# A change to a kernel

A Trainium2 kernel in raw Bass. Each change is traced through the code before it is run; then its result is given, and at the end why.

## The inputs

From the reference program:

~~~python
D_MODEL = 1024
BATCH = 1
SEQ = 256
DEPTH = 2
HEAD_DIM = 64
SB_HEADS = 8
FOX_HEADS = 8
DSA_HEADS = 8
DSA_KV_HEADS = 2
DSA_GROUP = DSA_HEADS // DSA_KV_HEADS
IDX_HEADS = 4
IDX_DIM = 64
BRANCH_WIDTH = SB_HEADS * HEAD_DIM
N_BRANCH = 3
D_FF = 4 * D_MODEL
ROPE_THETA = 500000.0
ROT_DIM = HEAD_DIM // 4
Q_BLOCK = 128
TOPK_MAX = 256
NORM_EPS = 1e-6
COL_SIZES = (
    SB_HEADS * HEAD_DIM, SB_HEADS * HEAD_DIM, SB_HEADS * HEAD_DIM,
    FOX_HEADS * HEAD_DIM, FOX_HEADS * HEAD_DIM, FOX_HEADS * HEAD_DIM,
    FOX_HEADS,
    DSA_HEADS * HEAD_DIM, DSA_KV_HEADS * HEAD_DIM, DSA_KV_HEADS * HEAD_DIM,
    IDX_HEADS * IDX_DIM, IDX_DIM, IDX_HEADS,
    N_BRANCH * D_MODEL,
)
COL_TOTAL = sum(COL_SIZES)
COL_SPLITS = tuple(sum(COL_SIZES[:i + 1]) for i in range(len(COL_SIZES) - 1))
N_MIXERS = 2
N_EVEN = (DEPTH + 1) // 2
N_ODD = DEPTH // 2
ALPHA = (2.0 * DEPTH) ** 0.25
BETA_INIT = (8.0 * DEPTH) ** -0.25
LN_EPS = 1e-5
GDN_K_HEADS = 4
GDN_V_HEADS = 8
def setup_inputs(seed=0):
    out = dict(first_inputs(seed))
    for name, value in second_inputs(seed + 1).items():
        if name != "x":
            out[name + "_2"] = value
    return out
def setup_inputs(seed=0):
    import zlib
    import numpy as np
    out = dict(_drawn_inputs(seed))
    spreads = {}
    factors = {'a_norm_w_2': 8.0, 'b_b_in_2': 4.734, 'b_sinks_2': 8.0, 'rel_bias_2': 2.714}
    for name, (base, spread) in spreads.items():
        noise = np.random.default_rng([zlib.crc32(name.encode()), seed]).standard_normal(out[name].shape)
        drawn = base * np.exp(spread * noise) if base else spread * noise
        out[name] = jnp.asarray(drawn.astype(out[name].dtype))
    for name, factor in factors.items():
        out[name] = (out[name] * factor).astype(out[name].dtype)
    return out
~~~

## The kernel

This version passes the check below. Parts that the changes do not touch are left out, as marked.

~~~python
from contextlib import ExitStack, contextmanager
import numpy as np
import concourse.bass as bass
from concourse import mybir
F32 = mybir.dt.float32
F32R = mybir.dt.float32r
I32 = mybir.dt.int32
U32 = mybir.dt.uint32
ALU = mybir.AluOpType
ACT = mybir.ActivationFunctionType
AX_X = mybir.AxisListType.X
P = 128
T = 256
NT = T // P
# ... lines 15 to 18 left out
BW = 512
# ... lines 20 to 56 left out
def constants():
# ... lines 58 to 85 left out
    return np.concatenate([np.asarray(a, np.float32) for a in parts.values()], 1).copy(), at
CONSTS, CONST_AT = constants()
class Core:
# ... lines 89 to 94 left out
        self.banks = [ctx.enter_context(nc.psum_tensor(f"bank{i}", [P, BANK], F32)) for i in range(8)]
# ... lines 96 to 102 left out
    def weight_ring(self):
        with self.nc.sbuf_tensor("upper_ring", [P, SLOTS - KEPT, SLOT], F32) as ring, \
                self.nc.sbuf_tensor("x_high", [P, KC, T], F32R) as high, self.nc.sbuf_tensor("x_low", [P, KC, T], F32R) as low:
            self.upper_ring, self.xh, self.xl = ring[:], high[:], low[:]
# ... lines 107 to 134 left out
    def first_unit(self, name, given=None):
        with ExitStack() as memory:
            high, low = given or (memory.enter_context(self.nc.sbuf_tensor(f"{name}_{part}", [P, UNIT], F32R, side="right"))[:]
# ... lines 138 to 141 left out
    def second_unit(self, name):
        with ExitStack() as memory:
            for part, buffers in (("high1", self.high), ("low1", self.low)):
                buffers.append(memory.enter_context(
# ... lines 146 to 148 left out
    def unit(self, buffers, u, raw, halves):
        _, k, cols = raw.shape
        place = buffers[0][:, u % 2 * UNIT // 2:] if halves else buffers[u % 2]
        return place[:, 0:k * cols].rearrange("p (k n) -> p k n", k=k)
# ... lines 153 to 170 left out
class Weights:
    def __init__(self, core, tag, slots, plan, following=None, first_slot=0):
        self.core, self.slots, self.plan, self.following, self.first_slot = core, slots, plan, following, first_slot
        self.landed = [core.sem(f"{tag}_landed{i}") for i in range(slots)]
        self.tile_used = core.sem(f"{tag}_tile_used")
    def tile(self, n, chunks, cols):
        return self.core.slot((self.first_slot + n) % self.slots)[:, 0:chunks * cols].rearrange("p (c n) -> p c n", c=chunks)
    def load(self, sp, n):
        chunks, parts = self.plan[n]
        cols = sum(a.shape[2] for a in parts)
        at = 0
        for i, a in enumerate(parts):
            w = a.shape[2]
            dma = sp.dma_start(self.tile(n, chunks, cols)[:, :, at:at + w], a)
            at += w
            dma.then_inc(self.landed[n % self.slots], 16)
    def fill(self, sp, first=0, last=None):
# ... lines 188 to 194 left out
    def load_behind(self, sp, n):
# ... lines 196 to 198 left out
        elif self.following is not None:
            self.following.load(sp, n - len(self.plan))
    def wait(self, pe, n):
        before = sum(len(self.plan[i][1]) for i in range(n % self.slots, n + 1, self.slots))
        pe.wait_ge(self.landed[n % self.slots], 16 * before)
def rows(a, chunks):
    return a.rearrange("(p k) n -> p k n", k=chunks)
def rows_by_chunk(a):
    return a.rearrange("(k p) n -> p k n", p=P)
def tidy(core, sems, last=None):
# ... lines 209 to 230 left out
class Affine:
# ... lines 232 to 249 left out
    def wait(self, eng, name):
        eng.wait_ge(self.fetched, self.there[name])
# ... lines 252 to 254 left out
class Lead:
    def __init__(self, core, w, tile, raw, halves, there=None):
        self.core, self.w, self.tile, self.raw, self.halves, self.there = core, w, tile, raw, halves, there
    def high(self, act, u):
        if self.there is None:
            self.w.wait(act, self.tile)
        else:
            act.wait_ge(self.there, 16)
        return act.copy(self.core.unit(self.core.high, u, self.raw(u), self.halves), self.raw(u))
def mlp_lead(core, w, first):
    return Lead(core, w, first, lambda u: w.tile(first, KC, BW)[:, :, u * 2 * P:(u + 1) * 2 * P], False)
def projection_lead(core, w, first, there=None):
# ... lines 267 to 272 left out
class Turned:
    def __init__(self, core, tag, banks):
        self.core, self.banks = core, banks
# ... lines 276 to 294 left out
    def high(self, act, b):
        act.wait_ge(self.turned, b + 1)
        act.copy(self.part(self.core.xh, b), self.banks[b][:]).then_inc(self.x_high, 1)
    def low(self, dve, b):
        dve.wait_ge(self.x_high, b + 1)
        dve.tensor_tensor(self.part(self.core.xl, b), self.banks[b][:], self.part(self.core.xh, b), ALU.subtract)\
           .then_inc(self.x_low, 1)
    def keep(self, eng, b):
        eng.wait_ge(self.turned, b + 1)
        copy(eng, self.core, self.part(self.core.xT, b), self.banks[b][:]).then_inc(self.kept(), 1)
    def wait_high(self, pe, c):
        pe.wait_ge(self.x_high, c // 2 + 1)
    def wait_low(self, pe, c):
        pe.wait_ge(self.x_low, c // 2 + 1)
class Norm(Turned):
    BY_HALVES, BY_TOKENS = ((0, 0), (1, 0), (0, 1), (1, 1)), ((0, 0), (0, 1), (1, 0), (1, 1))
    def __init__(self, core, tag, eps, row, banks, dst=None, shifted=False, alpha=None, following=None, order=BY_HALVES,
                 early=True, centered=None):
# ... lines 313 to 364 left out
    def gain(self, eng, t, half):
        cols = slice(half * BANK, (half + 1) * BANK)
        return eng.tensor_tensor(self.core.flat_xT()[:, t, cols], self.half(t, half), self.core.affine.rows[:, 0, cols],
                                 ALU.mult)
    def gains(self, pool, added=True):
        if not self.shifted:
            self.core.affine.wait(pool, self.row)
# ... lines 372 to 379 left out
    def last_rows(self, dve):
        self.core.affine.wait(dve, self.row)
# ... lines 382 to 394 left out
    def last_sums(self, dve, ready, bank):
# ... lines 396 to 403 left out
        for t, half in self.order:
# ... lines 405 to 408 left out
            if (t, half) == (0, 1):
                if self.shifted:
                    self.moments(dve, 0, done)
                    self.core.affine.wait(dve, self.row)
# ... lines 413 to 474 left out
class Start:
    def __init__(self, core, a, w):
        self.core, self.a, self.w = core, a, w
        self.s = {n: core.sem(f"start_{n}") for n in ("x0", "x1", "ident", "consts", "first_columns", "warm")}
    def load(self, sp):
        core, s = self.core, self.s
# ... lines 481 to 484 left out
        chunks, parts = self.w.plan[0]
        tile, cols = self.w.tile(0, chunks, BW), 2 * P
# ... lines 487 to 492 left out
def first_norm_part(core, start, norm, lead, small_loads):
# ... lines 494 to 499 left out
    def pool_program(pool):
        pool.memset(norm.warm, 1.0).then_inc(s["warm"], 1)
        core.affine.wait(pool, norm.row)
        pool.wait_ge(s["x1"], 16)
        norm.gain(pool, 1, 0).then_inc(norm.s["gained"], 1)
    def pe_program(pe):
        pe.wait_ge(s["ident"], 16)
        norm.turn_rows(pe)
    def act_program(act):
        act.wait_ge(s["warm"], 1)
        act.activation(norm.warm, norm.warm, ACT.Sqrt)
        for t in range(NT):
            act.wait_ge(s[f"x{t}"], 16)
            for half in range(2):
                norm.squares(act, t, half, core.banks[4 + 2 * half + t][:])
            norm.root(act, t)
        act.wait_ge(norm.s["step"], 3)
        act.mul(norm.dst[:, 0, :], core.flat_xT()[:, 0, :], norm.views["rstd"][:, 0, :]).then_inc(norm.s["normed0"], 1)
        for u in range(2):
            lead.high(act, u).then_inc(norm.s["led"], 1)
    def dve_program(dve):
        dve.wait_ge(s["x0"], 16)
        core.affine.wait(dve, norm.row)
        for half in range(2):
            norm.step(norm.gain(dve, 0, half))
        norm.first_part(dve, 0)
        assert norm.invert(dve, 0) == 3
        norm.first_part(dve, 1)
        dve.wait_ge(s["x1"], 16)
        norm.step(norm.gain(dve, 1, 1))
        dve.wait_ge(norm.s["step"], norm.invert(dve, 1))
        dve.wait_ge(norm.s["gained"], 1)
        dve.tensor_scalar(norm.dst[:, 1, :], core.flat_xT()[:, 1, :], norm.views["rstd"][:, 1, :], None, ALU.mult)\
           .then_inc(norm.s["normed1"], 1)
    return Part(sync_program, pool_program, pe_program, act_program, dve_program)
class Part:
    def __init__(self, sync, pool, pe, act, dve):
        self.sync, self.pool, self.pe, self.act, self.dve = sync, pool, pe, act, dve
def run(core, part):
    with core.nc.Block() as block:
        @block.sync
        def _(sp):
            part.sync(sp)
        @block.gpsimd
        def _(pool):
            part.pool(pool)
        @block.tensor
        def _(pe):
            part.pe(pe)
        @block.scalar
        def _(act):
            part.act(act)
        @block.vector
        def _(dve):
            part.dve(dve)
def run_all(core, *parts):
    with core.nc.Block() as block:
        @block.sync
        def _(sp):
            for part in parts:
                part.sync(sp)
        @block.gpsimd
        def _(pool):
            for part in parts:
                part.pool(pool)
        @block.tensor
        def _(pe):
            for part in parts:
                part.pe(pe)
        @block.scalar
        def _(act):
            for part in parts:
                part.act(act)
        @block.vector
        def _(dve):
            for part in parts:
                part.dve(dve)
def output_part(core, tag, w, first, norm, lead=None, before=None, behind=None, beside=None, ahead=None, route=None,
                after=None):
    nc = core.nc
    s = {n: core.sem(f"{tag}_{n}") for n in ("weight_high", "weight_low", "unit_used", "first_sum")}
    x = Turned(core, tag, core.banks[4:8])
    half_k = KC // 2
    UNITS_HERE = 4
    def raw(u):
# ... lines 585 to 590 stand in the diff
        for n in range(2):
            sp.wait_ge(s["weight_low"], 2 * (n + 1))
            sp.sem_inc(w.tile_used, 1)
            (behind or w.load_behind)(sp, first + n)
        norm.fetch(sp)
        if after is not None:
            after(sp)
    def pool_program(pool):
        if beside is not None:
            beside(pool)
        norm.gains(pool)
    def act_program(act):
        for u in range(UNITS_HERE):
            if u % 2 == 0:
# ... lines 605 to 611 stand in the diff
            if ahead is not None and u in (1, 2):
                ahead.high(act, u - 1)
        if route is None:
            norm.behind(act, s["unit_used"], UNITS_HERE, lead, lambda t, half: core.banks[2 * half + t][:])
        else:
# ... lines 617 to 644 stand in the diff
        else:
# ... lines 646 to 652 stand in the diff
                for b in range(4):
                    x.low(dve, b)
            if ahead is not None and u in (1, 2):
                ahead.low(dve, u - 1)
        norm.last_sums(dve, {(0, 0): (s["unit_used"], 2), (0, 1): (s["first_sum"], 1), (1, 1): (s["unit_used"], UNITS_HERE)},
                       lambda t, half: core.banks[2 * half + t][:])
        if route is not None:
            route.dve(dve)
    return Part(sync_program, pool_program, pe_program, act_program, dve_program)
def add_to_x(dve, xs, more, alpha):
    if alpha is None:
        return dve.tensor_tensor(xs, more, xs, ALU.add)
    return dve.scalar_tensor_tensor(out=xs, in0=xs, scalar=alpha, in1=more, op0=ALU.mult, op1=ALU.add)
def pair(core, n):
    return core.banks[2 * (n % 2)], core.banks[2 * (n % 2) + 1]
def split_projection_part(core, tag, w, jobs, x=None, first_bank=0, before=None, beside=None, angles=None, side=None,
                          joined=False):
    nc = core.nc
    s = {n: core.sem(f"{tag}_{n}") for n in ("weight_high", "weight_low", "unit_used", "act_stored", "dve_stored")}
    units = []
    for n, (tile, form, cols, store) in enumerate(jobs):
        units += [(n, part) for part in (range(4) if cols == BW else [None, 0, 1] if form == "KV" else [None])]
    split = [u for u, (n, part) in enumerate(units) if part is not None]
    first_unit = [min(u for u, (m, part) in enumerate(units) if m == n) for n in range(len(jobs))]
    last_unit = [max(u for u, (m, part) in enumerate(units) if m == n) for n in range(len(jobs))]
    half_k = KC // 2
    lead = 2 if x is not None else 0
    def banks_of(n):
        return core.banks[first_bank + 2 * (n % 2)], core.banks[first_bank + 2 * (n % 2) + 1]
    def stored_after(n, half):
        tile, form, cols, store = jobs[n]
        return last_unit[n] - 2 if form == "T" and half == 0 and cols == BW else last_unit[n]
    def raw(u):
        n, part = units[u]
        tile, form, cols, store = jobs[n]
        wt = w.tile(tile, KC, cols)
        if form != "N":
            return wt[:, :, part * P:(part + 1) * P]
        h, k = divmod(part, 2)
        return wt[:, half_k * k:half_k * (k + 1), h * 2 * P:(h + 1) * 2 * P]
    def unit(buffers, u):
        return core.unit(buffers, split.index(u), raw(u), True)
    def x_waits(pe, c, low):
        if x is not None and c % 2 == 0:
            if low:
                x.wait_low(pe, c)
            else:
                x.wait_high(pe, c)
    def sync_program(sp):
        if before is not None:
            before(sp)
        for n, (tile, form, cols, store) in enumerate(jobs):
            u = last_unit[n]
            if u in split:
                sp.wait_ge(s["weight_low"], split.index(u) + 1)
            else:
                sp.wait_ge(s["unit_used"], u + 1)
            sp.sem_inc(w.tile_used, 1)
            if side is None or n < side.LOADS:
                w.load_behind(sp, tile)
            if side is not None and n == 0:
                side.store(sp)
    def pool_program(pool):
        if beside is not None:
            beside(pool)
    def pe_program(pe):
        for u, (n, part) in enumerate(units):
            tile, form, cols, store = jobs[n]
            if side is not None:
                side.pe(pe, u)
            banks = banks_of(n)
            if n >= 2 and u == first_unit[n]:
                pe.wait_ge(s["act_stored"], n - 1)
                pe.wait_ge(s["dve_stored"], n - 1)
            if part is None:
                w.wait(pe, tile)
                if x is not None:
                    pe.wait_ge(x.kept(), 4)
                wt = w.tile(tile, KC, cols)
                for t in range(NT):
# ... lines 733 to 739 left out
            if m >= lead:
                pe.wait_ge(s["weight_high"], m - lead + 1)
            elif joined:
# ... lines 743 to 746 left out
            if form != "N":
                for j, (buffers, x_low) in enumerate(passes):
                    if buffers is core.low:
                        pe.wait_ge(s["weight_low"], m + 1)
                    for c in range(KC):
                        if u == 0 and buffers is core.high:
                            x_waits(pe, c, x_low)
                        mm = pe.matmul(banks[part // 2][:, (part % 2) * T:(part % 2 + 1) * T],
                                       unit(buffers, u)[:, c, :], (core.xl if x_low else core.xh)[:, c, :],
                                       start=(j == 0 and c == 0), stop=(j == 2 and c == KC - 1))
            else:
                h, k = divmod(part, 2)
                for t in range(NT):
                    for j, (buffers, x_low) in enumerate(passes):
                        if j == 2 and t == 0:
                            pe.wait_ge(s["weight_low"], m + 1)
                        for c in range(half_k):
                            mm = pe.matmul(banks[t][:, h * 2 * P:(h + 1) * 2 * P],
                                           (core.xl if x_low else core.xh)[:, half_k * k + c, t * P:(t + 1) * P],
                                           unit(buffers, u)[:, c, :], start=(k == 0 and j == 0 and c == 0),
                                           stop=(k == 1 and j == 2 and c == half_k - 1))
# ... lines 768 to 773 left out
    def act_program(act):
# ... lines 775 to 777 left out
        for u in range(len(units) + 2):
            stores(act, 0, u, "act_stored")
            if u in split and split.index(u) >= lead:
                m = split.index(u)
                if m == lead or units[u][1] == 0:
                    w.wait(act, jobs[units[u][0]][0])
                if m >= 2:
                    act.wait_ge(s["unit_used"], split[m - 2] + 1)
                act.copy(unit(core.high, u), raw(u)).then_inc(s["weight_high"], 1)
# ... lines 787 to 792 left out
    def dve_program(dve):
        for u in range(len(units) + 2):
            stores(dve, 1, u, "dve_stored")
            if u in split:
                m = split.index(u)
                if m >= lead:
                    dve.wait_ge(s["weight_high"], m - lead + 1)
                elif joined:
                    x.wait_led(dve, m)
                dve.tensor_tensor(unit(core.low, u), raw(u), unit(core.high, u), ALU.subtract)\
                   .then_inc(s["weight_low"], 1)
# ... lines 804 to 812 left out
    part, _ = split_projection_part(core, *args, joined=first is not None, **kinds)
# ... lines 814 to 817 left out
def copy(eng, core, out, in_):
    return eng.copy(out, in_) if eng is core.nc.scalar else eng.tensor_copy(out, in_)
# ... lines 820 to 823 left out
def keep_T(core, dst, factor=None):
    def store(eng, half, bank):
        out = dst[:, 2 * half:2 * half + 2, :]
        in_ = bank[:].rearrange("p (a b) -> p a b", a=2)
        return copy(eng, core, out, in_) if factor is None else scaled(eng, core, out, in_, factor)
    return store
def keep_N(core, dst):
    def store(eng, half, bank):
        out = dst[:, half, :]
        return copy(eng, core, out, bank[:, 0:out.shape[1]])
    return store
class GateLogits:
    STEPS = 10
    def __init__(self, core, tag, w, first, out, halves=(0, 1), bank=6):
        self.core, self.w, self.first, self.out, self.halves = core, w, first, out, halves
        self.banks = core.banks[bank:bank + NT]
        self.stored, self.before = core.sem("logits_stored"), NT * {"stick": 0, "forget": 2, "rope": 3, "index": 4, "sparse": 5}[tag]
# ... lines 841 to 851 left out
    def some(self, pe, start, end):
        for j, t, c in self.products[start:end]:
            if (t, c) == (0, 0):
                self.w.wait(pe, self.first + j)
# ... lines 856 to 870 left out
class SplitLogits(GateLogits):
    def __init__(self, core, tag, w, first, out, half, parts, before, lows, led=False, by_pool=False, bank=6):
        super().__init__(core, tag, w, first, out, (half,), bank)
        self.parts, self.units, self.lows, self.led = parts, before, lows, led
        self.low = parts.s["pool_low" if by_pool else "low"]
    def raw(self, c):
        return self.w.tile(self.first, KC, BW)[:, c, :]
    def refill(self, sp):
        sp.wait_ge(self.low, self.lows + KC)
        sp.sem_inc(self.w.tile_used, 1)
        self.w.load_behind(sp, self.first)
    def step(self, pe, c):
        if c >= KC:
            return
        core, p, u = self.core, self.parts, self.units + c
        high, low = p.place[u % p.PLACES]
        pe.wait_ge(p.s["high"], u + 1)
        for j, (x, weights) in enumerate(((core.xh, high), (core.xl, high), (core.xh, low))):
            if j == 2:
                pe.wait_ge(self.low, self.lows + c + 1)
# ... lines 891 to 894 left out
    def act(self, act, c):
        if c == 0:
            self.w.wait(act, self.first)
# ... lines 898 to 906 left out
class BehindProjections:
# ... lines 908 to 915 left out
    def turns(self, pe):
        self.stored(pe, 6)
        self.branches.wait(pe, 0)
# ... lines 919 to 922 left out
        self.s, self.first, self.second = index, first, second
# ... lines 924 to 930 left out
def softmax_part(core, tag, at, heads, q, k, v, mask, out, bias=None, sink=None, ready=None, logits=None, beside=None,
# ... lines 932 to 996 left out
    def dve_program(dve):
# ... lines 998 to 1039 left out
        for t in range(NT):
            for g in range(heads // per_bank):
                hs = slice(g * per_bank, (g + 1) * per_bank)
# ... lines 1043 to 1064 left out
def stick_stage(core, tag, at, qT, kT, v, out, logits):
# ... lines 1066 to 1080 left out
    with nc.Block() as block:
# ... lines 1082 to 1154 left out
        def _(act):
            for i in range(PAIRS + 1):
                n = i
                if n < PAIRS:
                    if n >= 2:
                        act.wait_ge(s["diff"], 2 * n - 2)
                    for h, c in heads(n):
                        act.wait_ge(s["scores"], h + 1)
                        act.copy(z[:, n % 2, c:c + TRI], core.banks[h % 2][:, 0:TRI]).then_inc(s["kept"], 1)
# ... lines 1164 to 1172 left out
            act.copy(out[:, 1, :], core.banks[5][:])
# ... lines 1174 to 1192 left out
        self.core, self.rows, self.turned, self.fl, self.b, self.rest, self.logits = core, rows, turned, fl, b, rest, logits
# ... lines 1194 to 1203 left out
        core, s = self.core, self.s
# ... lines 1205 to 1228 left out
        core, s, e = self.core, self.s, self.e
# ... lines 1230 to 1264 left out
def turn_chunks(core, pe, bank, rows, chunks):
    for i, c in enumerate(chunks):
# ... lines 1267 to 1269 left out
class Parts:
# ... lines 1271 to 1273 left out
        self.s = {n: core.sem(f"parts_{n}") for n in ("high", "low", "pool_low", "used")}
    def high(self, act, u, raw):
        if u >= self.PLACES:
            act.wait_ge(self.s["used"], u - self.PLACES + 1)
        act.copy(self.place[u % self.PLACES][0], raw).then_inc(self.s["high"], 1)
# ... lines 1279 to 1281 left out
class Branches:
    def __init__(self, core, memory, i):
        self.high, self.low = (memory.enter_context(core.nc.sbuf_tensor(f"branch_{part}{i}", [P, 2, BW // P, T], F32R))[:]
                               for part in ("high", "low"))
        self.s = {n: core.sem(f"branch_{n}") for n in ("high", "low")}
    def part(self, x, b, n):
        return x[:, b % 2, 2 * n:2 * n + 2, :].rearrange("p a b -> p (a b)")
    def keep_high(self, act, b, n, bank):
        act.copy(self.part(self.high, b, n), bank[:]).then_inc(self.s["high"], 1)
# ... lines 1291 to 1294 left out
    def wait(self, pe, b):
        pe.wait_ge(self.s["low"], 2 * b + 2)
def keep_turned(core, eng, dst, bank, chunks):
    n = len(chunks)
    return copy(eng, core, dst[:, chunks[0]:chunks[0] + n, :], bank[:, 0:n * T].rearrange("p (a b) -> p a b", b=T))
class Angles:
    def __init__(self, core, start, positions, cos, sin, tmp):
        self.core, self.start, self.positions, self.cos, self.sin = core, start, positions, cos, sin
# ... lines 1303 to 1311 left out
        s, pos, posf, ang, turns, cos, sin, core = (self.s, self.pos, self.posf, self.ang, self.turns, self.cos, self.sin,
                                                    self.core)
# ... lines 1314 to 1337 left out
class Rope:
# ... lines 1339 to 1341 left out
        self.core, self.proj, self.flat, self.tmp = core, proj, flat, tmp
# ... lines 1343 to 1361 left out
    def lay_queries(self, act):
        act.wait_ge(self.s["rotated"], self.GROUPS)
        for t in range(NT):
            act.mul(self.flat[:, t, 0:512], self.proj[:, t, 8:520], HD ** -0.5).then_inc(self.s["queries"], 1)
            act.copy(self.flat[:, t, 768:1024], self.proj[:, t, 776:1032]).then_inc(self.s["queries"], 1)
# ... lines 1367 to 1374 left out
def index_part(core, tag, at, forget, earlier, rope, rows, turned, cT, wi, mask, first, second):
# ... lines 1376 to 1388 left out
    def pe_program(pe):
# ... lines 1390 to 1397 left out
        for n in range(5):
            if n == 4:
                turned.wait(pe, 1)
# ... lines 1401 to 1404 left out
        for h in range(HI):
            r = slice(HD * (h % 2), HD * (h % 2) + HD)
# ... lines 1407 to 1479 left out
def gate_part(core, tag, at, w, first, branches, logits, y, sparse, earlier, rows, parts, before, lows):
    prod, at = core.part(at, 4, BANK)
    s = {n: core.sem(f"{tag}_{n}") for n in ("sigmoid", "product", "sum", "turned", "first_half")}
    NB, C = 3, BW // P
    UNITS_HERE, EARLY_UNITS = NB * 2 * C, 4
    LAST = UNITS_HERE - C
    EARLIER = lows - EARLY_UNITS
# ... lines 1487 to 1490 left out
    def raw(u):
        b, half, c = of(u)
        return w.tile(first + b, C, D)[:, c, half * BANK:(half + 1) * BANK]
# ... lines 1494 to 1501 left out
    def pe_program(pe):
        for u in range(UNITS_HERE):
# ... lines 1504 to 1511 left out
            if u == 4 * C:
                branches.wait(pe, 2)
# ... lines 1514 to 1521 left out
        for t in range(NT):
            for u in range(LAST, UNITS_HERE):
# ... lines 1524 to 1531 left out
        high, low = parts.place[(before + u) % parts.PLACES]
# ... lines 1533 to 1542 left out
    def act_program(act):
        def high(u):
            if u % (2 * C) == 0:
                w.wait(act, first + of(u)[0])
# ... lines 1547 to 1549 left out
        for u in range(UNITS_HERE):
# ... lines 1551 to 1559 left out
            if u + 2 < UNITS_HERE:
                high(u + 2)
    def dve_program(dve):
# ... lines 1563 to 1575 left out
        for u in range(UNITS_HERE):
# ... lines 1577 to 1599 left out
def mlp_part(core, tag, w, first, steps, gated, x, norm, lead, memory, before=None, beside=None):
    nc = core.nc
    chunks = 2 if gated else BW // P
# ... lines 1603 to 1610 left out
    names = ("weight_high", "weight_low", "unit_used", "active", "product", "hidden_high", "hidden_low", "first_sum")
# ... lines 1612 to 1616 left out
    hh, hl = sbuf("hh", [P, 2, chunks, T], F32R), sbuf("hl", [P, 2, chunks, T], F32R)
    hidden = sbuf("hidden", [P, 2, len(yields), BANK], F32)
    def raw(u):
        n, half = divmod(u, 2)
        if role[n][0] == "up":
            return w.tile(first + n, KC, BW)[:, :, half * 2 * P:(half + 1) * 2 * P]
        return w.tile(first + n, chunks, D)[:, :, half * BANK:(half + 1) * BANK]
    def unit(buffers, u):
        return core.unit(buffers, u, raw(u), False)
# ... lines 1626 to 1635 left out
    def sync_program(sp):
        if before is not None:
            before(sp)
        for n in range(n_tiles):
            sp.wait_ge(s["weight_low"], 2 * (n + 1))
# ... lines 1641 to 1647 left out
    def pe_program(pe):
# ... lines 1649 to 1652 left out
        for u, tokens in [(u, range(NT)) for u in range(n_units - 2 if by_tokens else n_units)] + (last if by_tokens else []):
            n, half = divmod(u, 2)
            kind, i = role[n]
            if u >= 2:
                pe.wait_ge(s["weight_high"], u - 1)
            else:
                x.wait_led(pe, u)
            if kind == "up":
# ... lines 1661 to 1666 left out
                for f in range(2):
                    for j, (buffers, x_low) in enumerate(passes(u)):
                        if buffers is core.low and f == 0:
                            pe.wait_ge(s["weight_low"], u + 1)
                        for c in range(KC):
                            if u == 0 and f == 0 and buffers is core.high and c % 2 == 0:
# ... lines 1673 to 1676 left out
                            mm = pe.matmul(bank[:, f * T:(f + 1) * T], unit(buffers, u)[:, c, f * P:(f + 1) * P],
                                           (core.xl if x_low else core.xh)[:, c, :], start=(j == 0 and c == 0),
                                           stop=(j == 2 and c == KC - 1))
            else:
                pe.wait_ge(s["hidden_low"], hidden_count(i, yields[-1]))
                for t in tokens:
                    for j, (buffers, h_low) in enumerate(passes(u)):
                        if j == 2 and t == 0:
                            pe.wait_ge(s["weight_low"], u + 1)
                        for c in range(chunks):
                            mm = pe.matmul(core.banks[4 + 2 * t + half][:],
                                           (hl if h_low else hh)[:, i % 2, c, t * P:(t + 1) * P],
                                           unit(buffers, u)[:, c, :],
                                           start=(i == 0 and j == 0 and c == 0),
                                           stop=(i == steps - 1 and j == 2 and c == chunks - 1))
                    if t == 0 and (u == n_units - 1 or by_tokens and u == n_units - 2):
                        mm.then_inc(s["first_sum"], 1)
            if NT - 1 in tokens:
                mm.then_inc(s["unit_used"], 1)
        norm.turn_rows(pe)
    def act_program(act):
        for b in range(4):
            x.high(act, b)
        for u in range(n_units + 1):
            if 2 <= u < n_units:
                if u % 2 == 0:
                    w.wait(act, first + u // 2)
                act.wait_ge(s["unit_used"], u - 1)
                act.copy(unit(core.high, u), raw(u)).then_inc(s["weight_high"], 1)
# ... lines 1706 to 1715 left out
            if step is not None and step[1] in yields:
# ... lines 1717 to 1720 left out
                act.copy(split_piece(hh, i, half), hidden_piece(i, half)).then_inc(s["hidden_high"], 1)
        norm.behind(act, s["unit_used"], n_units, lead, lambda t, half: core.banks[4 + 2 * t + half][:])
    def dve_program(dve):
        for u in range(n_units + 1):
            if u < n_units:
                if u >= 2:
                    dve.wait_ge(s["weight_high"], u - 1)
                else:
                    x.wait_led(dve, u)
                dve.tensor_tensor(unit(core.low, u), raw(u), unit(core.high, u), ALU.subtract)\
                   .then_inc(s["weight_low"], 1)
# ... lines 1732 to 1897 left out
        core = Core(nc, ctx)
        core.cos = core.sbuf("cos", [P, NT, ROT // 2])
        core.sin = core.sbuf("sin", [P, NT, ROT // 2])
        core.b_forget = core.sbuf("b_forget", [P, DEPTH, KC])
        core.bias_there = core.sem("bias_there")
        core.thirds = core.sbuf("thirds", [P, KC], F32R)
        core.angle_room = core.sbuf("angle_room", [P, 36])
        core.affine = Affine(core, a)
        core.band = Band(core, a)
# ... lines 1907 to 1918 left out
    raw, end = core.part(0, 16, PAD + T)
# ... lines 1920 to 1936 left out
        self.core, self.a, self.raw, self.conv, self.taps, self.alog, self.dt = core, a, raw, conv, taps, alog, dt
# ... lines 1938 to 1951 left out
        core, s, band = self.core, self.s, self.core.band
# ... lines 1953 to 1998 left out
        core, s = self.core, self.s
# ... lines 2000 to 2034 left out
def delta_part(core, a, w, first, side, z, ba, g, nw, vb, kbg, kdec, qd, fading, DT, AT, qkT, S, TT, W, B, beside):
# ... lines 2036 to 2042 left out
    grp = [slice(4 * n, 4 * n + 4) for n in range(4)]
# ... lines 2044 to 2061 left out
    def pe_program(pe):
        def gate_products(start, end):
            for i in range(start, end):
                half, t, c = i // 16, i // 8 % 2, i % 8
                if i % 16 == 0:
                    w.wait(pe, first + half)
# ... lines 2068 to 2095 left out
        for n, (t, h0) in enumerate(groups):
# ... lines 2097 to 2108 left out
            ts = slice(t * P, (t + 1) * P)
# ... lines 2110 to 2244 left out
        then(dve.tensor_tensor(g["be"], g["eg"][:, 1, :], beta[:, 1, :], ALU.mult))
# ... lines 2246 to 2269 left out
    def act_program(act):
        def keep_z(half, t):
            act.wait_ge(s["z_sums"], 2 * half + t + 1)
            act.copy(z[:, t, half * BANK:(half + 1) * BANK], core.banks[6 + t][:]).then_inc(s["z_kept"], 1)
# ... lines 2274 to 2297 left out
        for k in range(1, LEVELS):
            for n in range(4):
# ... lines 2300 to 2303 left out
                act.copy(W[:, n, :, :].rearrange("p a b -> p (a b)"), core.banks[n % 2][:]).then_inc(s["W"], 1)
# ... lines 2305 to 2330 left out
def gdn_scan_part(core, a, w, S, qkT, vb, kbg, kdec, qd, vn0, vn1, state, wT, o, z, st, nw, delta):
# ... lines 2332 to 2405 left out
    def act_program(act):
        def rows(t, banks, ready):
# ... lines 2408 to 2410 left out
            for g in range(2):
                act.copy(o[:, t, g * BANK:(g + 1) * BANK], banks[g][:]).then_inc(s["kept"], 1)
# ... lines 2413 to 2428 left out
        self.core, self.a = core, a
# ... lines 2430 to 2497 left out
    part, _ = softmax_part(core, "swa", SWA_LOWER, SWA_HEADS, lambda h: qT[HD * (h % 2):HD * (h % 2) + HD, h // 2, :],
                  lambda h: kT[HD * (h % 2):HD * (h % 2) + HD, h // 8, :],
                  lambda h, j: v[:, j, (h // 8) * HD:(h // 8 + 1) * HD],
                  lambda h, t: bias[:, h, P:T] if t == 0 else bias[:, h, :], core.flat_xT(), sink=core.band.sink,
                  ready=(core.band.sems["back"], 16), beside=beside)
    run(core, part)
class UnitRing:
# ... lines 2505 to 2507 left out
    def raw(self, u):
        k = self.units[u % len(self.units)][0].shape[1]
        return self.places[u % len(self.places)].rearrange("p (k n) -> p k n", k=k)
# ... lines 2511 to 2518 left out
    def wait(self, eng, u):
        slot = u % len(self.places)
        eng.wait_ge(self.landed[slot], 16 * sum(len(self.units[v % len(self.units)])
                                                for v in range(slot, u + 1, len(self.places))))
# ... lines 2523 to 2526 left out
def moe_unit(a, kind, i, part):
    e, n = divmod(i, STEPS)
    cols = slice(n * FB, (n + 1) * FB)
# ... lines 2530 to 2551 left out
def keep_pick(act, r, m, s, banks):
    act.copy(two_places(r["pickT"], m), banks[0][:].rearrange("p (k n) -> p k n", k=2)).then_inc(s["pickT"], 1)
    act.copy(two_places(r["slot_gate"], m), banks[1][:, 0:2]).then_inc(s["pickT"], 1)
def gather(pe, r, x, chunks, banks):
    for n, c in enumerate(chunks):
# ... lines 2557 to 2560 left out
def keep_x(eng, core, x, m, chunks, banks, kept):
    for n, bank in enumerate(banks):
        out = two_places(x, m)[:, :, chunks[2 * n]:chunks[2 * n] + 2, :].rearrange("p k c n -> p c k n")
        copy(eng, core, out, bank[:].rearrange("p (c k n) -> p c k n", c=2, k=2)).then_inc(kept, 1)
def spread(pe, r, m, t, banks):
    for half in range(2):
        cols = slice(half * BANK, (half + 1) * BANK)
        turned = r["pickT"][:, place(m), t * P:(t + 1) * P]
        pe.matmul(banks[half][:], turned, r["yh"][:, cols], start=True, stop=False)
        mm = pe.matmul(banks[half][:], turned, r["yl"][:, cols], start=False, stop=True)
    return mm
def unit_of(buffers, ring, u):
    k = ring.raw(u % len(ring.units)).shape[1]
    return buffers[u % UNITS].rearrange("p (k n) -> p k n", k=k)
class FirstUnits:
    def __init__(self, core, ring, r):
        self.core, self.ring, self.r = core, ring, r
        self.s = {n: core.sem(f"first_units_{n}") for n in ("high", "x_high", "x_low")}
    def high(self, act, u):
        self.ring.wait(act, u)
        act.copy(unit_of(self.r["high"], self.ring, u), self.ring.raw(u)).then_inc(self.s["high"], 1)
    def low(self, dve, u):
        dve.wait_ge(self.s["high"], u + 1)
        dve.tensor_tensor(unit_of(self.r["low"], self.ring, u), self.ring.raw(u), unit_of(self.r["high"], self.ring, u),
                          ALU.subtract)
    def x_high(self, act, norm, t):
        act.wait_ge(norm.s[f"normed{t}"], 1)
        act.copy(self.r["x_high"][:, t, :], self.core.x[:, t, :]).then_inc(self.s["x_high"], 1)
# ... lines 2589 to 2592 left out
class Route:
    def __init__(self, core, r, first_units):
        self.core, self.r, self.first_units = core, r, first_units
# ... lines 2596 to 2605 left out
        core = self.core
# ... lines 2607 to 2612 left out
    def keep(self, act, t, b):
        core = self.core
        act.wait_ge(self.s[f"turned{t}"], b + 1)
        act.copy(core.xT[:, 2 * b:2 * b + 2, t * P:(t + 1) * P],
# ... lines 2617 to 2619 left out
        core, r = self.core, self.r
# ... lines 2621 to 2626 left out
    def gather(self, pe, t, rows, banks):
        r, done = self.r, None
        for n, chunks in enumerate(self.pairs):
            for c in chunks:
# ... lines 2631 to 2636 left out
    def sync(self, sp, ring):
        for n in range(MOE_PLACES):
            ring.wait(sp, n)
    def pe(self, pe):
        core, r, s = self.core, self.r, self.s
# ... lines 2642 to 2669 left out
    def act(self, act):
        core, r, s, norm, ahead = self.core, self.r, self.s, self.norm, self.first_units
# ... lines 2672 to 2688 left out
        for n, chunks in enumerate(self.pairs):
            act.wait_ge(s["gathered"], n + 1)
            keep_x(act, core, r["xh"], 0, chunks, self.high_banks[n:n + 1], s["x_high"])
# ... lines 2692 to 2694 left out
        keep_x(act, core, r["xl"], 0, self.pairs[-1], self.low_banks[3:4], s["x_low"])
    def choose_experts(self, dve, t):
        core, r, s = self.core, self.r, self.s
        lg, top, index, first, oh = (r[n][:, t, :] for n in ("logits", "top", "index", "first", "onehot"))
# ... lines 2699 to 2710 left out
        core, r, s = self.core, self.r, self.s
# ... lines 2712 to 2731 left out
        core, r, s = self.core, self.r, self.s
# ... lines 2733 to 2737 left out
    def dve(self, dve):
        core, r, s, ahead = self.core, self.r, self.s, self.first_units
# ... lines 2740 to 2747 left out
        for n, chunks in enumerate(self.pairs[:-1]):
            dve.wait_ge(s["gathered"], len(self.pairs) + n + 1)
            keep_x(dve, core, r["xl"], 0, chunks, self.low_banks[n:n + 1], s["x_low"])
class LastNorm:
    POOLS = (0, 1)
    def __init__(self, core, r, out, s):
        self.core, self.out, self.s = core, out, s
# ... lines 2755 to 2773 left out
    def pool(self, pool):
        core, s = self.core, self.s
        core.affine.wait(pool, "ln11")
# ... lines 2777 to 2781 left out
    def act(self, act, first):
        core, s, mv, rstd = self.core, self.s, self.views["mv"], self.views["rstd"]
# ... lines 2784 to 2791 left out
        for half in range(2):
            act.wait_ge(s["gained"], half + 2)
            act.copy(self.half(core.x, 1, half), core.banks[2 + half][:])
    def dve(self, dve, first, added):
        core, s, mv, rstd = self.core, self.s, self.views["mv"], self.views["rstd"]
# ... lines 2797 to 2832 left out
        core.affine.wait(dve, "ln11")
# ... lines 2834 to 2841 left out
def expert_stage(core, ring, order, r, s, out):
    nc = core.nc
    norm = LastNorm(core, r, out, s)
    high, low, xh, xl, hh, hl, sg = (r[n] for n in ("high", "low", "xh", "xl", "hh", "hl", "sg"))
    SPREAD, TURN, GATHER = (LAG, LAG + 2), LAG + 4, range(LAG + 4, LAG + 12, 2)
    n_units = len(order)
    position = {unit: u for u, unit in enumerate(order)}
# ... lines 2849 to 2854 left out
    def unit(buffers, u):
        return unit_of(buffers, ring, u)
# ... lines 2857 to 2863 left out
    with nc.Block() as block:
        @block.sync
        def _(sp):
            ring.load(sp, MOE_PLACES)
            for u in range(n_units - 1):
                wait_split(sp, "weight_low", u)
                ring.load(sp, u + len(ring.places))
            norm.sync(sp)
            for n in range(MOE_PLACES):
                ring.wait(sp, n_units + n)
# ... lines 2874 to 2877 left out
        def _(pe):
            for u, (kind, i, part) in enumerate(order):
                m, own = divmod(i, STEPS)
                wait_split(pe, "weight_high", u)
# ... lines 2882 to 2891 left out
                for j, (buffer, other_low) in enumerate(((high, False), (high, True), (low, False))):
                    wt = unit(buffer, u)
                    if j == 2:
                        wait_split(pe, "weight_low", u)
                    if u == n_units - 1:
                        continue
                    if kind == "up":
                        for c in range(4):
                            mm = pe.matmul(core.banks[i % 2][:], (xl if other_low else xh)[:, place(m), 4 * part + c, :],
# ... lines 2901 to 2909 left out
                if u == n_units - 1:
                    for half in range(2):
                        for j, (buffer, hidden) in enumerate(((high, hh), (high, hl), (low, hh))):
                            for c in range(2):
                                mm = pe.matmul(core.banks[4 + half][:], hidden[:, i % 2, c, :],
                                               unit(buffer, u)[:, c, half * BANK:(half + 1) * BANK],
# ... lines 2916 to 2952 left out
            for half in range(2):
                cols = slice(half * BANK, (half + 1) * BANK)
# ... lines 2955 to 2964 left out
        def _(act):
            def split(u):
                if u in range(AHEAD, n_units + AHEAD):
                    ring.wait(act, u)
                    if u >= UNITS:
                        act.wait_ge(s["unit_used"], u - UNITS + 1)
                    act.copy(unit(high, u), ring.raw(u)).then_inc(s["weight_high"], 1)
            for u in range(n_units + UNITS):
# ... lines 2973 to 2998 left out
                if done in turn_after:
# ... lines 3000 to 3003 left out
                    act.copy(flat(hh, i), turned_bank(i)).then_inc(s["hidden_high"], 1)
# ... lines 3005 to 3008 left out
        def _(dve):
            def split(u):
                if u in range(AHEAD, n_units + AHEAD):
                    dve.wait_ge(s["weight_high"], u - AHEAD + 1)
                    dve.tensor_tensor(unit(low, u), ring.raw(u), unit(high, u), ALU.subtract)\
                       .then_inc(s["weight_low"], 1)
            for u in range(n_units + UNITS):
                done = u - UNITS
                if done in up_done:
# ... lines 3018 to 3028 left out
                    if own - 1 in GATHER and m % 2:
                        n = GATHER.index(own - 1)
                        dve.wait_ge(s["gathered"], 4 * (m - 1) + 2 * n + 2)
                        keep_x(dve, core, xl, m + 1, range(2 * n, 2 * n + 2), core.banks[7:8], s["x_low"])
                if done in last_down:
                    m = last_down[done]
                    for half in range(2):
                        cols = slice(half * BANK, (half + 1) * BANK)
# ... lines 3037 to 3067 left out
def early_memory(core, r, memory):
    memory.enter_context(core.nc.sbuf_tensor("moe_room", [P, 16], F32, side="right"))
    for name, shape in (("x_high", [P, NT, D]), ("x_low", [P, NT, D]), ("xh", [P, 3, KC, CAP]), ("xl", [P, 3, KC, CAP]),
# ... lines 3071 to 3075 left out
def moe_stages(core, ring, r, out):
    nc = core.nc
    order = moe_order()
    with ExitStack() as memory:
# ... lines 3080 to 3084 left out
        s = {n: core.sem(f"moe_{n}") for n in (
            "picked", "pick_turned", "pickT", "gathered", "silu", "product", "turned", "hidden_high", "hidden_low",
            "x_high", "x_low", "y_high", "y_low", "weight_high", "weight_low", "unit_used", "spread", "added", "moved",
# ... lines 3088 to 3135 left out
def second_block(core, a, r, ring, gdn, results, lower, between, early):
# ... lines 3137 to 3176 left out
    units = [r[n].rearrange("p a k n -> p (a k n)")[:, 0:UNIT] for n in ("xh", "xl")]
# ... lines 3178 to 3198 left out
~~~

## The check

Each version is built for the chip and then run in the instruction-level simulator with its race detector on. The run must end, and the outputs must be finite and agree with the reference within bounds. A version can fail by a data race, a semaphore race, a deadlock, NaN or inf, wrong values, a read of memory that it has not written, or a refusal by the build. The simulator fills memory that was never written with NaN and refuses most reads of bytes that still belong to an earlier tile.

## Change 1, to the kernel above

~~~diff
--- before.py
+++ after.py
@@ -585,6 +585,10 @@
         return w.tile(first + u // 2, KC, BW)[:, half_k * (u % 2):half_k * (u % 2 + 1), :]
     def unit(buffers, u):
         return core.unit(buffers, u, raw(u), False)
+    def shared(u):
+        return (slice(0, 2), slice(2, half_k)) if u == 0 else (slice(0, half_k), None)
+    def rounded(u):
+        return u + 2
     def sync_program(sp):
         if before is not None:
             before(sp)
@@ -605,7 +609,8 @@
                 w.wait(act, first + u // 2)
             if u >= 2:
                 act.wait_ge(s["unit_used"], u - 1)
-            act.copy(unit(core.high, u), raw(u)).then_inc(s["weight_high"], 1)
+            chunks = shared(u)[0]
+            act.copy(unit(core.high, u)[:, chunks, :], raw(u)[:, chunks, :]).then_inc(s["weight_high"], 1)
             if u == 0:
                 for b in range(4):
                     x.high(act, b)
@@ -617,28 +622,29 @@
             route.act(act)
     def pe_program(pe):
         x.turn(pe, core.flat_xT())
-        for u, t in [(0, 0), (0, 1), (1, 0), (1, 1), (2, 0), (3, 0), (2, 1), (3, 1)]:
+        for u, tokens in [(0, (0, 1)), (1, (0,)), (1, (1,)), (2, (0,)), (3, (0,)), (2, (1,)), (3, (1,))]:
             n, part = divmod(u, 2)
-            pe.wait_ge(s["weight_high"], u + 1)
+            pe.wait_ge(s["weight_high"], rounded(u))
             passes = [(core.xh, core.high), (core.xl, core.high), (core.xh, core.low)]
             if u == 0:
                 passes = [passes[0], passes[2], passes[1]]
             for j, (xs, buffers) in enumerate(passes):
-                if t == 0 and buffers is core.low:
+                if tokens[0] == 0 and buffers is core.low:
                     pe.wait_ge(s["weight_low"], u + 1)
-                for c in range(half_k):
-                    if n == 0 and t == 0 and c % 2 == 0:
-                        if xs is core.xl:
-                            x.wait_low(pe, half_k * part + c)
-                        elif buffers is core.high:
-                            x.wait_high(pe, half_k * part + c)
-                    mm = pe.matmul(core.banks[2 * n + t][:],
-                                   xs[:, half_k * part + c, t * P:(t + 1) * P], unit(buffers, u)[:, c, :],
-                                   start=(part == 0 and j == 0 and c == 0),
-                                   stop=(part == 1 and j == 2 and c == half_k - 1))
-            if u == UNITS_HERE - 1 and t == 0:
+                for t in tokens:
+                    for c in range(half_k):
+                        if n == 0 and t == 0 and c % 2 == 0:
+                            if xs is core.xl:
+                                x.wait_low(pe, half_k * part + c)
+                            elif buffers is core.high:
+                                x.wait_high(pe, half_k * part + c)
+                        mm = pe.matmul(core.banks[2 * n + t][:],
+                                       xs[:, half_k * part + c, t * P:(t + 1) * P], unit(buffers, u)[:, c, :],
+                                       start=(part == 0 and j == 0 and c == 0),
+                                       stop=(part == 1 and j == 2 and c == half_k - 1))
+            if u == UNITS_HERE - 1 and tokens == (0,):
                 mm.then_inc(s["first_sum"], 1)
-            if t == NT - 1:
+            if tokens[-1] == NT - 1:
                 mm.then_inc(s["unit_used"], 1)
         if route is None:
             norm.turn_rows(pe)
@@ -646,7 +652,11 @@
             route.pe(pe)
     def dve_program(dve):
         for u in range(UNITS_HERE):
-            dve.wait_ge(s["weight_high"], u + 1)
+            if shared(u)[1] is not None:
+                chunks = shared(u)[1]
+                w.wait(dve, first + u // 2)
+                dve.tensor_copy(unit(core.high, u)[:, chunks, :], raw(u)[:, chunks, :]).then_inc(s["weight_high"], 1)
+            dve.wait_ge(s["weight_high"], rounded(u))
             dve.tensor_tensor(unit(core.low, u), raw(u), unit(core.high, u), ALU.subtract)\
                .then_inc(s["weight_low"], 1)
             if u == 0:
~~~

### Trace

1. The diff, hunk by hunk.
 - Hunk 1 adds `shared(u)` and `rounded(u)`. For u = 0 the chunks are `slice(0, 2)` and `slice(2, half_k)`; otherwise `slice(0, half_k)` and None. `rounded(u)` is u + 2.
 - Hunk 2 (`act_program`): the copy into `unit(core.high, u)` covers only `shared(u)[0]`, still with one increment of `weight_high`.
 - Hunk 3 (`pe_program`): the loop visits unit 0 once with tokens (0, 1). The wait becomes `rounded(u)`, the token loop moves inside the pass loop, and the tests for `first_sum` and `unit_used` use `tokens`. Banks 0 to 3 are touched.
 - Hunk 4 (`dve_program`): for u = 0 VectorE waits for the weight tile, copies chunks 2 and 3 into `core.high` and increments `weight_high`. Its wait becomes `rounded(u)`.

2. Shapes. KC = D_MODEL / P = 8, so `half_k = KC // 2` is 4. `raw(u)` slices 4 chunks, and `slice(0, 2)` with `slice(2, 4)` covers them with no gap or overlap. All four chunks of unit 0 get written, by two engines. Units 1 to 3 are written whole by ScalarE.

3. Is the new VectorE copy legal? `dve.tensor_copy(unit(core.high, u)[:, chunks, :], raw(u)[:, chunks, :])` reads float32 SBUF and writes F32R SBUF on the same 128 partitions. `copy` already sends `keep_x(dve, core, r["xl"], ...)` through `eng.tensor_copy`. Its source is waited for with `w.wait(dve, first + u // 2)`, which is `landed >= 16 * before`, the same condition ScalarE uses. The tile is refilled only after `sp.wait_ge(s["weight_low"], 2 * (n + 1))`, which follows the subtractions that read it. The operand and the source are in order.

4. The totals on `weight_high`. ScalarE gives one for each of u = 0, 1, 2, 3, and VectorE gives one for u = 0: five in all. PE waits for 2, 3, 4, 5, and VectorE for the same values. The last wait, `rounded(3)` = 5, can be met. No count is too large, so there is no hang from a missing increment.

5. A cycle? VectorE at u = 0 needs the tile and then `weight_high >= 2`, which its own copy and ScalarE's first copy supply. It then gives `weight_low` 1 and the four `x.low`. PE at unit 0 takes xh·high, then xh·low after `weight_low >= 1`, then xl·high after `x.wait_low`. ScalarE at u = 2 waits for `unit_used >= 1`, which unit 0's last matmul gives. No step of this chain waits on a later one, so no deadlock appears.

6. The PE loop and PSUM. For unit 0, pass j = 0 runs t = 0 with 4 chunks into bank 0, then t = 1 with 4 chunks into bank 1. `start` is true at c = 0 of each, once per bank, and the two groups lie in separate banks, so neither clears the other's bits. Passes 1 and 2 accumulate. Unit 1 then adds to bank 0 and bank 1 with `stop` at part 1, j = 2, c = 3. Units 2 and 3 do the same for banks 2 and 3 in the old order. `x.wait_high` and `x.wait_low` sit under t == 0, which precedes t = 1 inside each pass, so the second token half reads x after the same waits.

7. The signals to the norm. `unit_used` rises after (0, (0, 1)), (1, (1,)), (2, (1,)) and (3, (1,)): values 1 to 4, as before. `first_sum` fires at (3, (0,)). `norm.last_sums` waits for `unit_used` 2 for half 0, `first_sum` for (0, 1), and `unit_used` 4 for (1, 1). These still name the completed banks.

8. Which increments bring `weight_high` to 2? PE's first wait is `pe.wait_ge(s["weight_high"], 2)`. It is meant to count ScalarE's chunks 0–1 of unit 0 and VectorE's chunks 2–3 of unit 0. The other source of increments is ScalarE's second trip. At u = 1 `if u % 2 == 0` skips the tile wait, and `if u >= 2` skips the wait on `unit_used`. Between the two copies stand only the four `x.high(act, b)`, each behind `act.wait_ge(self.turned, b + 1)`. The transposes that give `turned` are issued in `x.turn(pe, core.flat_xT())`, ahead of PE's wait on `weight_high`. So can ScalarE's unit 1 copy complete while VectorE has not finished its own?

9. Looking for an order that closes it. VectorE's copy would have to precede ScalarE's u = 1 copy through some semaphore. ScalarE waits there for `landed` and `turned` only; neither is raised by VectorE in the printed lines (the body of `turn` is left out, but PE issues it). `ahead.high(act, u - 1)` comes after the u = 1 copy. Nothing in the printed lines makes ScalarE wait for VectorE. The Trainium skill's architecture page says the engines run in parallel and synchronize only through semaphores. The schedule ScalarE u = 0 (value 1), ScalarE u = 1 (value 2), PE passes, VectorE u = 0 (value 3) is therefore allowed.

10. What PE reads in that schedule. Pass 0 multiplies `unit(core.high, 0)[:, c, :]` for c = 0 to 3. The `x.wait_high` waits are ScalarE's, and all four `x.high` come before ScalarE's u = 1. The first wait that VectorE must satisfy is `weight_low >= 1`, in pass 1. So chunks 2 and 3 can be read while VectorE's copy is unordered with them: a data race behind the ambiguous wait.

11. VectorE's own wait suffers likewise. After its copy it waits for `weight_high >= 2` and then subtracts `unit(core.high, 0)`. ScalarE's two increments can meet that value while VectorE's own copy is still in flight. The VectorE page of the Trainium skill states that the DRAIN does not make a same-engine read after write safe without a semaphore. This is the same fault on a second waiter.

12. Do later waits share it? At unit 1 the value is 3. The ScalarE increment for u = 2 needs `unit_used >= 1`, hence PE's unit 0, hence `weight_low` 1, which VectorE issues after its copy and its wait. By then PE has passed its `weight_low` wait, so the waits for 3, 4 and 5 count the intended set, up to the in-flight question of step 11. The trouble is concentrated at value 2.

13. Unit 0's buffer at the start of the part. VectorE now writes `core.high` there without a wait on an earlier reader, as ScalarE did. The caller that places this part among others is left out, so nothing is concluded from it.

14. Weighing. Shapes, banks, totals and the refill order hold. The fault is the shared counter: the waits for value 2 can be met by ScalarE's units 0 and 1 in place of ScalarE's and VectorE's shares of unit 0. That follows from the code's order on every run, whatever the timing. The data race on chunks 2–3 of `core.high` is its consequence and ranks second, since a report may name it instead. Values may even come out right on a kind schedule, but the detector is expected to reject the wait, so a semaphore race is the forecast.

Verdict before the run: it fails with a semaphore race (chance of passing: 7 in 100).

### Result

The version failed with a semaphore race.

~~~text
SemaphoreRace: Activation (I-4610) increments semaphore 233:mix_out_weight_high from 2 to 3 and is not ordered after DVE (I-4839)'s wait for it >= 2, which can be met by DVE (I-4837) (incremented it to 2) and also by this update: on hardware the wait may pass after either.
~~~

## Trying a fix

Steps 8, 9 and 11 found this: I-4610 is ScalarE's unit 1 copy, raising `mix_out_weight_high` from 2 to 3, unordered after I-4837, VectorE's share, and I-4839, its wait for 2. ScalarE must wait for both shares before unit 1; this also mends PE's wait without another semaphore.

~~~diff
--- before.py
+++ after.py
@@ -610,4 +610,6 @@
             if u >= 2:
                 act.wait_ge(s["unit_used"], u - 1)
+            if u == 1:
+                act.wait_ge(s["weight_high"], rounded(0))
             chunks = shared(u)[0]
             act.copy(unit(core.high, u)[:, chunks, :], raw(u)[:, chunks, :]).then_inc(s["weight_high"], 1)
~~~

Only the two shares can now bring `weight_high` to 2, and ScalarE's later increments follow both, so the waits for 2 to 5 each count a fixed set. VectorE's share needs only its tile, so the new wait closes no cycle; totals stay at five and no semaphore is added. The remaining risk is the hidden one of step 13: VectorE may write `core.high` before an earlier part's reader is known to be done. That order rests on left-out lines. Chance of passing: 85 in 100.

The patched version passed the check.

The pass confirms that the added wait orders ScalarE's later increments after both shares, and that no other fault stops the check; that includes the risk from step 13, though the version was not run on a chip. It cures the fault and keeps the shared copy. It gives up the overlap of ScalarE's unit 1 copy with VectorE's share, an order that the data alone do not need.

## Why change 1 failed

The rule is that of a wait for at least a count where every increment adds 1, as here: an increment it did not count must be ordered after the wait or after all the increments it counted. Before the change ScalarE alone raised `weight_high`, so program order ensured this. On a chip (not run) PE or the subtraction could use chunks 2 and 3 before the copy lands; timing may hide it.

The trace in hindsight. The forecast was right, and steps 8, 9 and 11 decided it. The message names VectorE's own wait; PE's wait for the same value has the same ambiguity but was not the one reported. Step 12's recount holds: only the value 2 is ambiguous, since ScalarE's u = 2 copy needs `unit_used` 1, which needs `weight_low` 1. The data race on chunks 2 and 3, ranked second, was not reported; in the patched version PE's first wait can be met only after both shares. The order that step 13 left open rests on left-out lines, and the passing run reported nothing there.

To carry over. When a second engine is made to increment an existing counter, check for each wait whether some increment that it is not meant to count, from either engine, is ordered neither after the wait nor after all the increments that it is meant to count. If so, one cure is to count the new engine's work on a semaphore that it alone raises and wait for both counts; another, used here, is to make the engine whose increment may come early wait for the intended count first.
